# A change to a kernel

A Trainium2 kernel in Tile. Each change is traced through the code before it is run; then its result is given, and at the end why.

## The inputs

From the reference program:

~~~python
D_MODEL = 1024
BATCH = 1
SEQ = 512
DEPTH = 2
N_MIXERS = 2
SSM_GROUP = 16
SSM_GROUPS = D_MODEL // SSM_GROUP
SSM_STATE = 64
CONV_WIDTH = 3
FFN_HIDDEN = ((8 * D_MODEL + 3 * 256 - 1) // (3 * 256)) * 256
N_SSM_LAYERS = (DEPTH + 1) // 2
N_CONV_LAYERS = DEPTH // 2
RMS_EPS = 1e-6
DT_MIN = 1e-3
DT_MAX = 1e-1
N_ATTN_LAYERS = (DEPTH + 1) // 2
N_HGRN_LAYERS = DEPTH // 2
ATTN_HEAD_DIM = 64
ATTN_HEADS = D_MODEL // ATTN_HEAD_DIM
DILATED_PATTERNS = ((128, 1), (512, 4), (2048, 16))
N_GROUPS = len(DILATED_PATTERNS)
ROPE_THETA = 10000.0
HGRN_EXPAND = 128
HGRN_HEADS = D_MODEL // HGRN_EXPAND
HGRN_DK = HGRN_EXPAND
HGRN_DV = D_MODEL // HGRN_HEADS
HGRN_CHUNK = 64
D_FF = 4 * D_MODEL
LN_EPS = 1e-5
DEEPNORM_ALPHA = (2 * DEPTH) ** 0.25
DEEPNORM_BETA = (8 * DEPTH) ** -0.25
F32 = jnp.float32
_drawn_inputs = setup_inputs
def setup_inputs(seed=0):
    out = dict(first_inputs(seed))
    for name, value in second_inputs(seed + 1).items():
        if name != "x":
            out[name + "_2"] = value
    return out
def setup_inputs(seed=0):
    import zlib
    import numpy as np
    out = dict(_drawn_inputs(seed))
    spreads = {}
    factors = {'norm1_g': 4.498,
     'norm2_g': 6.319,
     'b_ada': 2.91,
     'ssm_a_re': 64.0,
     'ssm_a_im': 47.384,
     'ssm_log_step': 55.64,
     'ssm_b_re': 64.0,
     'ssm_b_im': 64.0,
     'ssm_c_re': 64.0,
     'ssm_c_im': 64.0,
     'final_g': 2.819,
     'hgrn_norm_g_2': 24.077,
     'lb_logits_2': 8.0}
    for name, (base, spread) in spreads.items():
        noise = np.random.default_rng([zlib.crc32(name.encode()), seed]).standard_normal(out[name].shape)
        drawn = base * np.exp(spread * noise) if base else spread * noise
        out[name] = __import__('jax').numpy.asarray(drawn.astype(out[name].dtype))
    for name, factor in factors.items():
        out[name] = (out[name] * factor).astype(out[name].dtype)
    return out
~~~

## The kernel

This version passes the check below. Parts that the changes do not touch are left out, as marked.

~~~python
# ... lines 1 to 4 stand in the diff
from concourse import mybir
from concourse._compat import with_exitstack
F32 = mybir.dt.float32
R32 = mybir.dt.float32r
I32 = mybir.dt.int32
AF = mybir.ActivationFunctionType
OP = mybir.AluOpType
PSUM = bass.MemoryType.PSUM
S = 512
D = 1024
KT = 8
RMS_EPS = 1e-6
LN_EPS = 1e-5
MAGIC = 12582912.0
def dap(t, off, pat):
    return bass.AP(tensor=t.tensor, offset=t.offset + off, ap=pat)
def make_consts():
    import numpy as np
    f = np.float32
    ident = np.eye(128, dtype=f)
    p = np.arange(128)
    one = np.ones((128, 1), f)
    ct = {
        "ident": ident,
        "sw": np.roll(ident, 64, axis=1),
        "sws": np.roll(ident, 64, axis=1) * np.where(p < 64, -1.0, 1.0).astype(f)[:, None],
        "sg": np.where(p < 64, -1.0, 1.0).astype(f)[:, None],
        "gs": np.where(p < 64, 1.0, -1.0).astype(f)[:, None],
        "hpi": one * f(math.pi / 2),
        "cm": one * (np.arange(64) != 0).astype(f)[None],
        "ci": one * np.arange(64, dtype=f)[None],
# ... lines 36 to 44 left out
    ct["m1"] = np.concatenate([prev, cur], 1)
    ct["m23"] = np.concatenate([cur, p3], 1)
# ... lines 47 to 51 left out
    ct["rst"] = one * (np.arange(512) % 64 != 0).astype(f)[None]
    offs, cols, o = {}, [], 0
    for k, v in ct.items():
        offs[k] = (o, v.shape[1])
        cols.append(v)
        o += v.shape[1]
    return np.ascontiguousarray(np.concatenate(cols, 1).astype(f)), offs
def make_rope():
    import numpy as np
# ... lines 61 to 63 left out
    ang = np.arange(S, dtype=f)[None, :] * inv[:, None]
# ... lines 65 to 69 left out
ROPE_ARR = make_rope()
VROWS0 = [("c", 8), ("norm1_g", 16), ("b_ada", 96)]
VROWS1 = [("norm2_g", 16), ("final_g", 8), ("conv_w", 24), ("hgrn_norm_g_2", 8), ("lb_logits_2", 16)]
VROWS2 = [("ln_mix_g_2", 16), ("ln_mix_b_2", 16), ("ln_ffn_g_2", 16), ("ln_ffn_b_2", 16)]
@with_exitstack
def body(ctx, tc, a, out, dbg=None, stop=None):
    nc = tc.nc
    V, A, P, T = nc.vector, nc.scalar, nc.gpsimd, nc.tensor
    const = ctx.enter_context(tc.tile_pool(name="const", bufs=1))
    act_p = ctx.enter_context(tc.tile_pool(name="act", bufs=1))
    raw_p = ctx.enter_context(tc.tile_pool(name="raw", bufs=3))
# ... lines 81 to 83 left out
    def psum(**cfg):
        es = stack()
        pool = es.enter_context(tc.tile_pool(name="ps_" + "_".join(cfg), bufs=1, space=PSUM, reuse_waits="tile"))
        for k, v in cfg.items():
            pools[k] = (pool, v)
        return es
    def pst(tag, shape=(128, 512)):
        pool, n = pools[tag]
        return pool.tile(list(shape), F32, name="ps_" + tag, tag="ps_" + tag, bufs=n)
    cmap = {}
    def load_consts(pool, first, last, eng=nc.scalar, **kw):
        o0 = CONST_OFF[first][0]
        o1 = sum(CONST_OFF[last])
# ... lines 97 to 101 left out
    def C(n):
        return cmap[n]
    xT = act_p.tile([128, KT, S], F32, name="xT")
    hhi = hlo = None
# ... lines 106 to 120 left out
    for i, nm in enumerate(("ssm_a_re", "ssm_a_im")):
# ... lines 122 to 130 left out
    for i, nm in enumerate(("ssm_b_re", "ssm_b_im")):
# ... lines 132 to 134 left out
        for nm, r in rows:
            eng.dma_start(rt[o:o + r, :], dap(a[nm], 0, [[128, r], [1, 128]]))
            o += r
    def rows_to_cols(rt, rows, i, tag="t"):
        n = sum(r for _, r in rows)
        pt = pst(tag)
# ... lines 141 to 144 left out
        for nm, r in rows:
# ... lines 146 to 148 left out
    for i, nm in enumerate(("ssm_c_re", "ssm_c_im")):
        nc.gpsimd.dma_start(crow[:, :, i, :], dap(a[nm], 0, [[64, 128], [64 * 128, 8], [1, 64]]))
    nc.gpsimd.dma_start(drow, dap(a["ssm_d"], 0, [[0, 128], [16, 64], [1, 16]]))
    ident = C("ident")
# ... lines 153 to 157 left out
    def load_x():
        for i, xt in enumerate(xtok):
            for j in range(2):
                pt = pst("x" if j else "t")
# ... lines 162 to 164 left out
    def load_raw(W, k0, nk, c0, ncol, M):
        raw = raw_p.tile([128, nk, ncol], F32, name="raw", tag="raw")
        nc.sync.dma_start(raw, dap(W, k0 * 128 * M + c0, [[M, 128], [128 * M, nk], [1, ncol]]))
        return raw
    mods = const.tile([128, 2, 48], F32, name="mods")
    def ada_pe(layer, m0, m1):
        for b in range(m0 // 2, m1 // 2):
            raw = raw_p.tile([128, 8, 256], F32, name="raw", tag="raw")
# ... lines 173 to 178 left out
            pt = pst("x")
# ... lines 180 to 185 left out
        for _ in range(n):
            if fillers:
                fillers.pop(0)()
    def ada_dve(layer, m0, m1):
        def one(b):
            def go():
                raw = raw_p.tile([128, 8, 256], F32, name="raw", tag="raw")
                nc.sync.dma_start(raw, dap(a["w_ada"], layer * D * 6 * D + b * 256, [[6 * D, 128], [128 * 6 * D, 8], [1, 256]]))
                acc = tm.tile([128, 256], F32, name="ada_acc", tag="ada_acc")
                V.tensor_scalar(acc, raw[:, 0, :], c_act[:, 0:1], None, op0=OP.mult)
                for k in range(1, 8):
                    V.scalar_tensor_tensor(acc, raw[:, k, :], c_act[:, k:k + 1], acc, op0=OP.mult, op1=OP.add)
                pt = pst("st")
                for s in range(2):
                    T.matmul(pt[:, s:s + 1], acc[:, s * 128:(s + 1) * 128], ones[:, 0:1], start=True, stop=True)
                o = layer * 48 + 2 * b
                V.tensor_tensor(mods[:, layer, 2 * b:2 * b + 2], pt[:, 0:2], VC["b_ada"][:, o:o + 2], op=OP.add)
            return go
        fillers.extend(one(b) for b in range(m0 // 2, m1 // 2))
# ... lines 205 to 211 left out
    def rstd_bc(ssum, ts, eps, inv=None, tag="st"):
        t0, n = ts
        nt = n // 128
        pt = pst(tag)
# ... lines 216 to 224 left out
        V.tensor_tensor(t, r, r, op=OP.mult)
        V.scalar_tensor_tensor(t, t, -0.5, v, op0=OP.mult, op1=OP.mult)
        V.scalar_tensor_tensor(r, t, 1.5, r, op0=OP.add, op1=OP.mult)
# ... lines 228 to 231 left out
    def accum_sq(ssum, m, ts, src):
        t0, n = ts
        dst = ssum[:, t0:t0 + n]
# ... lines 235 to 240 left out
    def split(hi, lo, src):
        A.copy(hi, src)
        V.tensor_tensor(lo, src, hi.bitcast(F32), op=OP.subtract)
# ... lines 244 to 248 left out
    def s5():
        rows_to_cols(vrow0, VROWS0, 0)
        A.activation(c_act, VC["c"], AF.Silu)
        def tiny(nm, n=64, pool=p1):
            return pool.tile([128, n], F32, name=nm)
        pt = pst("t")
# ... lines 255 to 300 left out
        A.activation(cs, ab, AF.Sin, scale=-1.0, bias=C("hpi"))
# ... lines 302 to 339 left out
        def swap(dst, src, eng=V):
# ... lines 341 to 368 left out
        V.tensor_scalar(th8, th, 8.0, None, op0=OP.mult)
# ... lines 370 to 409 left out
        def out_tables(f):
            g = slice(8 * f, 8 * f + 8)
            ft = pp.tile([128, 8, 8, 16], F32, name="ft", bufs=2)
            for i in range(2):
# ... lines 414 to 416 left out
                P.tensor_tensor(fi, c1[:, gs, None, :].to_broadcast([128, 4, 8, 16]), bc(pre_, slice(1, 9), gs), op=OP.mult)
                P.tensor_tensor(ft2, c2[:, gs, None, :].to_broadcast([128, 4, 8, 16]), bc(pim_, slice(1, 9), gs), op=OP.mult)
# ... lines 419 to 427 left out
        ssum = p1.tile([128, S], F32, name="w1t", tag="w1t", bufs=1)
        for k in range(KT):
            accum_sq(ssum, k, (0, S), xT[:, k, :])
        rb = rstd_bc(ssum, (0, S), RMS_EPS, tag="t")
        rbs = pp.tile([128, S], F32, name="rbs")
        A.copy(rbs, rb)
        ph1.close()
        psB.close()
        psC = psum(sD=1, sE=1, sF=1)
        hp_ = ctx.enter_context(tc.tile_pool(name="hh", bufs=1, side="right", reuse_waits="tile"))
        nonlocal hhi, hlo
        hhi = hp_.tile([128, KT, S], R32, name="hhi")
        hlo = hp_.tile([128, KT, S], R32, name="hlo")
        ps2 = pre.enter_context(tc.tile_pool(name="pre2", bufs=2, reuse_waits="tile"))
        def fg(x):
            return x.rearrange("p g c -> p (g c)")
        def rot(dst, src, sr, cr, op):
            rb_ = ps2.tile([128, 8, 64], F32, name="rb", bufs=1)
            tt(rb_, src, sr)
            q = pst("sB", (128, 8, 64))
            T.matmul(fg(q), C("sws"), fg(rb_), start=True, stop=True)
            tt(dst, src, cr)
            tt(dst, dst, q, op)
        def slab(f):
            g = slice(8 * f, 8 * f + 8)
# ... lines 453 to 455 left out
            A.activation(hf, hf, AF.Identity, bias=mod(0, 0)[:, f:f + 1])
            hc = ps2.tile([64, 8, 8, 16], F32, name="hc", bufs=1)
            for j in range(2):
                p = pst("sF" if j else "sA", (64, 4, 8, 16))
                for i in range(4):
                    T.transpose(p[:, i].rearrange("p g h -> p (g h)"), h[:, :, 7 - (4 * j + i)], ident)
                A.copy(hc[:, :, 4 * j:4 * j + 4, :].rearrange("p g l h -> p l g h"), p)
            ang, rn = (ps2.tile([128, 8, 64], F32, name=nm, bufs=1) for nm in ("ang", "rn"))
            sr, cr = (ps2.tile([128, 8, 64], F32, name=nm) for nm in ("sr", "cr"))
            tt(ang, w8[:, g][:, :, None].to_broadcast([128, 8, 64]), C("ci")[:, None, :].to_broadcast([128, 8, 64]))
            V.tensor_scalar(rn, ang, MAGIC, None, op0=OP.add)
            V.scalar_tensor_tensor(ang, rn, -MAGIC, ang, op0=OP.add, op1=OP.subtract)
            A.activation(sr, ang, AF.Sin, scale=-6.2831845)
            A.activation(rn, ang, AF.Abs)
            A.activation(cr, rn, AF.Sin, scale=-6.2831845, bias=C("hpi"))
            d0 = ps2.tile([128, 8, 64], F32, name="d0", bufs=1)
            P.tensor_tensor(d0, r8[:, g][:, :, None].to_broadcast([128, 8, 64]),
                            C("cm")[:, None, :].to_broadcast([128, 8, 64]), op=OP.mult)
            p = pst("sE", (128, 8, 64))
            for i in range(8):
                T.transpose(p[:, i, :], hc[:, i].rearrange("p l h -> p (l h)"), ident[0:64, 0:64])
            U = ps2.tile([128, 8, 64], F32, name="U", bufs=3)
            A.copy(U, p)
            yield
            p = pst("sB", (128, 8, 64))
# ... lines 481 to 487 left out
            rot(sp[:, :, 1:65], v, sr, cr, OP.subtract)
            yield
            ft = Ft[f]
            Y = ps2.tile([64, 8, 8, 16], F32, name="Y", bufs=1)
            for j in range(2):
                p = pst("sC", (64, 4, 8, 16))
                for i in range(4):
                    gi = 4 * j + i
                    T.matmul(p[:, i], U[:, gi, :], TT[:, :, 8 * f + gi, :], start=True, stop=False)
                    T.matmul(p[:, i], sp[:, gi, 0:64], ft[:, gi], start=False, stop=True)
                A.copy(Y[:, :, 4 * j:4 * j + 4, :].rearrange("p l g h -> p g l h"), p)
            p = pst("sD", (128, 8, 64))
            for l in range(8):
                T.transpose(p[:, l, :], Y[:, l].rearrange("p g h -> p (g h)"), ident[0:64, 0:64])
            y = ps2.tile([128, S], F32, name="y", bufs=1)
            A.activation(y.rearrange("p (c l) -> p l c", l=8), p, AF.Gelu_apprx_tanh)
            split(hhi[:, f, :], hlo[:, f, :], y)
            if f + 2 < 8:
                out_tables(f + 2)
            if stop == "s5":
                nc.sync.dma_start(dbg[:, f, :], y)
            yield
        pipeline([slab(f) for f in range(8)], 3)
        return psC
    psC = s5()
    psC.close()
# ... lines 514 to 520 stand in the diff
    if stop == "s5":
        return
    sm = ctx.enter_context(tc.tile_pool(name="sm", bufs=2, reuse_waits="tile"))
    wsp = ctx.enter_context(tc.tile_pool(name="wsp", bufs=3, reuse_waits="tile"))
    mixs = stack()
# ... lines 526 to 534 stand in the diff
        for k in range(0, nk, st):
            sl = slice(k, min(nk, k + st))
# ... lines 537 to 542 stand in the diff
        ps = pst("mm")
        cs = slice(sub * 128, sub * 128 + 128)
        for k in range(nk):
            h, l = xh[:, kx + k, t0:t0 + n], xl[:, kx + k, t0:t0 + n]
            T.matmul(ps[:, 0:n], hi[:, k, cs], h, start=(k == 0), stop=False)
            T.matmul(ps[:, 0:n], hi[:, k, cs], l, start=False, stop=False)
            T.matmul(ps[:, 0:n], lo[:, k, cs], h, start=False, stop=(k == nk - 1))
        return ps[:, 0:n]
    def run(blocks, xh, xl, kx, nk, k0=0, first=0, halves=HALF):
        if first:
            ld = [load(W, M, k0, nk, c0) for W, M, c0, _ in blocks[:first]]
            for ts in halves:
                for (W, M, c0, cb), w in zip(blocks[:first], ld):
                    for s in range(2):
                        cb(s, mm(w, s, xh, xl, kx, nk, ts), ts)
        for W, M, c0, cb in blocks[first:]:
            w = load(W, M, k0, nk, c0)
            pump()
            for s in range(2):
                cb(s, mm(w, s, xh, xl, kx, nk, FULL[0]), FULL[0])
    def chunks(nkt):
        sizes = [6] * ((nkt - 4) // 6)
        while sum(sizes) < nkt:
            sizes.append(4)
        assert sum(sizes) == nkt
        return [(sum(sizes[:i]), n) for i, n in enumerate(sizes)]
    def out_gemm(W, off, src, nkt, upd, done, feed=None):
        ch = chunks(nkt)
        W = dap(W, off, [[1, 1]])
        nch = len(ch)
        def part(c):
            k0, nk = ch[c]
            xh, xl, kx = src(c)
            last = c == nch - 1
            if not last:
                for b in range(4):
                    w = load(W, D, k0, nk, b * 256)
                    for s in range(2):
                        upd(2 * b + s, mm(w, s, xh, xl, kx, nk, FULL[0]), FULL[0], c, last)
            else:
                ld = [load(W, D, k0, nk, b * 512, 512) for b in range(2)]
                for ts in HALF:
                    for m in range(8):
                        upd(m, mm(ld[m // 4], m % 4, xh, xl, kx, nk, ts), ts, c, last)
                    done(ts)
        return ch, part
    def upd_gate(gcol, ssum):
        def upd(m, ps, ts, c, last):
            t0, n = ts
            x = xT[:, m, t0:t0 + n]
            V.scalar_tensor_tensor(x, ps, gcol[:, m:m + 1], x, op0=OP.mult, op1=OP.add)
            if last:
                accum_sq(ssum, m, ts, x)
        return upd
    def rms_to_h(gcol, shcol, ssum, ts, eps=RMS_EPS):
        t0, n = ts
        sl = slice(t0, t0 + n)
        rb = rstd_bc(ssum, ts, eps)
        for k in range(KT):
            t = sm.tile([128, n], F32, name="nt", tag="nt")
            V.scalar_tensor_tensor(t, xT[:, k, sl], gcol[:, k:k + 1], rb, op0=OP.mult, op1=OP.mult)
            A.activation(hhi[:, k, sl], t, AF.Identity, bias=shcol[:, k:k + 1])
            V.scalar_tensor_tensor(hlo[:, k, sl], t, shcol[:, k:k + 1], hhi[:, k, sl].bitcast(F32),
                                   op0=OP.add, op1=OP.subtract)
    def dump(nm):
        if stop == nm:
# ... lines 609 to 611 left out
    def ffn(w_in, w_in_off, w_out, w_out_off, F, gated, upd, done):
        Min = 2 * F if gated else F
        Wi = dap(w_in, w_in_off, [[1, 1]])
        hid = {}
        ch, part = out_gemm(w_out, w_out_off, lambda c: (hid[c][0], hid[c][1], 0), F // 128, upd, done)
        def up(c, first):
            k0, nk = ch[c]
            hi = hid_p.tile([128, 6, S], R32, name="hidh", tag="hidh")
            lo = hid_p.tile([128, 6, S], R32, name="hidl", tag="hidl")
            hid[c] = (hi, lo)
            blocks = []
            b = 0
            while b < nk:
                nb = min(2, nk - b)
                if gated:
# ... lines 627 to 631 left out
                    def cb_u(s, ps, ts, sil=sil, b=b):
                        sl = slice(ts[0], ts[0] + ts[1])
                        t = sil.pop((s, ts))
                        V.tensor_tensor(t, t, ps, op=OP.mult)
                        split(hi[:, b + s, sl], lo[:, b + s, sl], t)
                    blocks.append(((k0 + b) * 128, nb, cb_g))
                    blocks.append((F + (k0 + b) * 128, nb, cb_u))
                else:
                    def cb(s, ps, ts, b=b):
                        sl = slice(ts[0], ts[0] + ts[1])
# ... lines 642 to 648 left out
            ld = [load(Wi, Min, 0, 8, c0, nb * 128) for c0, nb, _ in blocks[:nf]]
# ... lines 650 to 677 left out
    def mix_add(m, ts, t):
        t0, n = ts
# ... lines 680 to 709 left out
    hid_p = tm = main.enter_context(tc.tile_pool(name="hid", bufs=2, reuse_waits="tile"))
    for ts in HALF:
# ... lines 712 to 722 left out
    def conv_blocks(Wc):
        st = {}
        def cb_c(s, ps, ts):
            t = tm.tile([128, ts[1]], F32, name="silu", tag="silu", bufs=4)
            A.copy(t, ps)
            st["c", s, ts] = t
        def mk_v(b):
            def cb_v(s, ps, ts):
                if (b, s) not in st:
                    cv = cv_p.tile([128, 2 + S], F32, name="cv", bufs=3)
                    V.memset(cv[:, 0:2], 0.0)
                    st[b, s] = cv
                V.tensor_tensor(st[b, s][:, 2 + ts[0]:2 + ts[0] + ts[1]], st.pop(("c", s, ts)), ps, op=OP.mult)
            return cb_v
        def mk_b(b):
            def cb_b(s, ps, ts):
                m = 2 * b + s
                if m % 4 == 0:
                    hid[m // 4] = tuple(hid_p.tile([128, 6, S], R32, name=n, tag=n) for n in ("hidh", "hidl"))
                hi, lo = hid[m // 4]
                cv = st.pop((b, s))
                t = cv_p.tile([128, S], F32, name="cvt")
                A.activation(t, cv[:, 2:2 + S], AF.Identity, scale=cw[:, 16 + m:17 + m])
                V.scalar_tensor_tensor(t, cv[:, 1:1 + S], cw[:, 8 + m:9 + m], t, op0=OP.mult, op1=OP.add)
                V.scalar_tensor_tensor(t, cv[:, 0:S], cw[:, m:m + 1], t, op0=OP.mult, op1=OP.add)
                V.tensor_tensor(t, t, ps, op=OP.mult)
                split(hi[:, m % 4, :], lo[:, m % 4, :], t)
            return cb_b
        bl = []
        for b in range(4):
            bl += [(Wc, 3 * D, D + b * 256, cb_c), (Wc, 3 * D, 2 * D + b * 256, mk_v(b)), (Wc, 3 * D, b * 256, mk_b(b))]
        return bl
    run(conv_blocks(dap(a["conv_w_in"], 0, [[1, 1]])), hhi, hlo, 0, 8, first=2)
    pump(len(fillers))
    ch, part = out_gemm(a["conv_w_out"], 0, lambda c: (hid[c][0], hid[c][1], 0), 8, upd_gate(mod(1, 2), ss2),
                        lambda ts: rms_to_h(gain[1, 4], mod(1, 3), ss2, ts))
    for c in range(2):
        part(c)
# ... lines 761 to 763 left out
    def final_rms(ts):
        t0, n = ts
        sl = slice(t0, t0 + n)
        rb = rstd_bc(ss3, ts, RMS_EPS)
        for k in range(KT):
            V.scalar_tensor_tensor(xT[:, k, sl], xT[:, k, sl], VC["final_g"][:, k:k + 1], rb, op0=OP.mult, op1=OP.mult)
            split(hhi[:, k, sl], hlo[:, k, sl], xT[:, k, sl])
    ffn(a["w_ffn_in"], D * 2 * FH, a["w_ffn_out"], FH * D, FH, True, upd_gate(mod(1, 5), ss3), final_rms)
    main.close()
# ... lines 773 to 775 left out
    def upd_deep(zsum, ncall):
        cnt = {}
        def upd(m, ps, ts, c, last):
            t0, n = ts
            sl = slice(t0, t0 + n)
            x = xT[:, m, sl]
# ... lines 782 to 785 left out
            if last:
                if m == 0:
                    V.tensor_copy(zsum[:, sl], x)
                else:
                    V.tensor_tensor(zsum[:, sl], zsum[:, sl], x, op=OP.add)
        return upd
    def layer_norm(gcol, bcol, zsum, ssq, ts, to_h=True):
        t0, n = ts
        sl = slice(t0, t0 + n)
        nt = n // 128
        pt = pst("st")
        for j in range(nt):
            T.matmul(pt[:, j:j + 1], zsum[:, t0 + j * 128:t0 + (j + 1) * 128], inv_d, start=True, stop=True)
        mu = sm.tile([128, 4], F32, name="ln_mu", tag="ln_mu")
        V.tensor_copy(mu[:, 0:nt], pt[:, 0:nt])
        mb = pst("st")
        for j in range(nt):
            T.matmul(mb[:, j * 128:(j + 1) * 128], mu[:, j:j + 1].to_broadcast([128, 128]), ident, start=True, stop=True)
        for k in range(KT):
            V.tensor_tensor(xT[:, k, sl], xT[:, k, sl], mb[:, 0:n], op=OP.subtract)
            accum_sq(ssq, k, ts, xT[:, k, sl])
        rb = rstd_bc(ssq, ts, LN_EPS)
        for k in range(KT):
            x = xT[:, k, sl]
            V.scalar_tensor_tensor(x, x, gcol[:, k:k + 1], rb, op0=OP.mult, op1=OP.mult)
            if to_h:
                A.activation(hhi[:, k, sl], x, AF.Identity, bias=bcol[:, k:k + 1])
                V.scalar_tensor_tensor(hlo[:, k, sl], x, bcol[:, k:k + 1], hhi[:, k, sl].bitcast(F32),
                                       op0=OP.add, op1=OP.subtract)
            A.activation(x, x, AF.Identity, bias=bcol[:, k:k + 1])
    def vcol(nm, layer):
        return VC[nm][:, 8 * layer:8 * layer + 8]
    at = stack()
    ap_ = at.enter_context(tc.tile_pool(name="at", bufs=2, reuse_waits="tile"))
    load_consts(ap_, "m1", "selB", bufs=1)
    rope = ap_.tile([128, 2, S], F32, name="rope", bufs=1)
    nc.scalar.dma_start(rope, a["rope"])
    DA = 3 * 3 * D
    Wa = dap(a["attn_w_in_2"], 0, [[1, 1]])
    zs, zq = new_ssum(), new_ssum()
    upd_a = upd_deep(zs, 4)
# ... lines 827 to 944 stand in the diff
            V.tensor_tensor(e2, mst2[:, :, :, 0], mx, op=OP.subtract)
            A.activation(e1, e1, AF.Exp, scale=0.125)
            A.activation(e2, e2, AF.Exp, scale=0.125)
            V.tensor_tensor(z, e1, pm[:, :, :, 1], op=OP.mult)
            V.tensor_tensor(f2, e2, mst2[:, :, :, 1], op=OP.mult)
            V.tensor_tensor(z, z, f2, op=OP.add)
# ... lines 951 to 959 stand in the diff
            f1 = sm8("jf1")
            V.tensor_copy(f1, pf)
# ... lines 962 to 996 stand in the diff
    m2 = stack()
    hid_p = tm = m2.enter_context(tc.tile_pool(name="hid2", bufs=2, reuse_waits="tile"))
    FF = a["ffn_w_up_2"].shape[2]
    zs, zq = new_ssum(), new_ssum()
    ffn(a["ffn_w_up_2"], 0, a["ffn_w_down_2"], 0, FF, False, upd_deep(zs, 0),
        lambda ts, zs=zs, zq=zq: layer_norm(vcol("ln_ffn_g_2", 0), vcol("ln_ffn_b_2", 0), zs, zq, ts))
    if dump("ffnb0"):
        return
    m2.close()
    hg = stack()
    hp = hg.enter_context(tc.tile_pool(name="hg", bufs=2, reuse_waits="tile"))
    hid_p = hg.enter_context(tc.tile_pool(name="hid3", bufs=1, reuse_waits="tile"))
    Wh = dap(a["hgrn_w_in_2"], 0, [[1, 1]])
    lbc = const.tile([128, 8], F32, name="lbc")
    olb = const.tile([128, 8], F32, name="olb")
    lt = VC["lb_logits_2"]
    lm = hp.tile([128, 8], F32, name="lm", bufs=1)
    le = hp.tile([128, 2, 8], F32, name="le", bufs=1)
    V.tensor_tensor(lm, lt[:, 0:8], lt[:, 8:16], op=OP.max)
    for i in range(2):
        V.tensor_tensor(le[:, i], lt[:, 8 * i:8 * i + 8], lm, op=OP.subtract)
    A.activation(le, le, AF.Exp)
    V.tensor_tensor(lm, le[:, 0], le[:, 1], op=OP.add)
    V.reciprocal(lm, lm)
    V.tensor_tensor(lbc, le[:, 1], lm, op=OP.mult)
    V.tensor_tensor(olb, le[:, 0], lm, op=OP.mult)
    inv_k = const.tile([128, 1], F32, name="inv_k")
    V.memset(inv_k, 1.0 / 128)
    aT = []
    for i in range(2):
        t = hp.tile([128, 4, 128], F32, name=f"aT{i}", bufs=1)
        P.memset(t, 0.0)
        aT.append(t)
    load_consts(hp, "tri", "rst", bufs=1)
    tri = C("tri").bitcast(I32)
    rst = C("rst")
    hid = {}
    psG.close()
    psG = psum(mm=3, ka=2, ho=1, kv=1, st=1)
    def hgrn_pair(b, first):
        wq = load(Wh, 3 * D, 0, 8, b * 256)
        wf = load(Wh, 3 * D, 0, 8, D + b * 256)
        w2 = lambda nm, **k: hp.tile([128, 2, S], F32, name=nm, **k)
        qs, ke, sg = w2("hq"), w2("hk"), w2("hsg", bufs=1)
        for ts in (HALF if first else FULL):
            sl = slice(ts[0], ts[0] + ts[1])
            for s in range(2):
                A.activation(qs[:, s, sl], mm(wq, s, hhi, hlo, 0, 8, ts), AF.Silu)
            for s in range(2):
                ps = mm(wf, s, hhi, hlo, 0, 8, ts)
                A.activation(sg[:, s, sl], ps, AF.Sigmoid)
                A.activation(ke[:, s, sl], ps, AF.Sigmoid, scale=-1.0)
        wv = load(Wh, 3 * D, 0, 8, 2 * D + b * 256)
        v = hp.tile([128, 4, 256], F32, name="hv")
        for t in range(4):
            ps = pst("mm")[:, 0:256]
            for k in range(8):
                h, l = (x[:, k, nat_tile(t)] for x in (hhi, hlo))
# ... lines 1055 to 1057 left out
            A.copy(v[:, t], ps)
        for s in range(2):
            m = 2 * b + s
            if m % 4 == 0:
                hid[m // 4] = tuple(hid_p.tile([128, 4, S], R32, name=n) for n in ("hidh", "hidl"))
            hi, lo = hid[m // 4]
            t = hp.tile([128, S], F32, name="hf")
# ... lines 1065 to 1069 left out
            ex = hp.tile([128, S], F32, name="hx")
            dec = hp.tile([128, 8], F32, name="hdec")
            A.activation(ex, bf, AF.Exp)
            A.activation(dec, bb[:, :, 63], AF.Exp)
            qd = hp.tile([128, S], F32, name="hqd")
            V.tensor_tensor(qd, qs[:, s], ex, op=OP.mult)
            ex2 = hp.tile([128, S], F32, name="hx")
            A.activation(ex2, bf, AF.Exp, scale=-1.0)
            V.tensor_scalar(ke[:, s], ke[:, s], olb[:, m:m + 1], None, op0=OP.mult)
            kd = hp.tile([128, S], F32, name="hkd", bufs=1)
            V.tensor_tensor(kd, ke[:, s], ex2, op=OP.mult)
            ex3 = hp.tile([128, 8, 64], F32, name="hx")
            V.tensor_tensor(ex3, bb[:, :, 63:64].to_broadcast([128, 8, 64]), bb, op=OP.subtract)
            A.activation(ex3, ex3, AF.Exp)
            kk = ex3.rearrange("p c i -> p (c i)")
            V.tensor_tensor(kk, kk, ke[:, s], op=OP.mult)
            kps = pst("ka", (128, 4, 128))
            for t_ in range(4):
                T.transpose(kps[:, t_], kk[:, nat_tile(t_)], ident)
            kt = hp.tile([128, 4, 128], F32, name="hkt", bufs=1)
            A.copy(kt, kps)
            aps = pst("ka", (128, 4, 128))
            for t_ in range(4):
                T.matmul(aps[:, t_], kd[:, nat_tile(t_)], qd[:, nat_tile(t_)], start=True, stop=True)
# ... lines 1094 to 1097 left out
            st = None
            for c in range(8):
                t_, hf = c // 2, c % 2
                rows = slice(64 * hf, 64 * hf + 64)
# ... lines 1102 to 1105 left out
                if c < 7:
# ... lines 1107 to 1113 left out
                    st = ns
# ... lines 1115 to 1122 left out
    ch, part = out_gemm(a["hgrn_w_out_2"], 0, lambda c: (hid[c][0], hid[c][1], 0), 8, upd_deep(zs2, 0),
# ... lines 1124 to 1129 left out
    psG = psum(mm=5, st=3)
# ... lines 1131 to 1135 left out
    hid_p = tm = m3.enter_context(tc.tile_pool(name="hid4", bufs=2, reuse_waits="tile"))
# ... lines 1137 to 1155 left out
def kernel(**inputs):
# ... lines 1157 to 1161 left out
    for name in _INS:
        v = _np.ascontiguousarray(inputs[name])
        arrays[f"in_{name}_dram"] = v
        args[name] = nc.dram_tensor(f"in_{name}_dram", v.shape, mybir.dt.from_np(v.dtype), kind="ExternalInput").ap()
    arrays["in_consts_dram"] = CONST_ARR
    args["consts"] = nc.dram_tensor("in_consts_dram", CONST_ARR.shape, F32, kind="ExternalInput").ap()
    arrays["in_rope_dram"] = ROPE_ARR
    args["rope"] = nc.dram_tensor("in_rope_dram", ROPE_ARR.shape, F32, kind="ExternalInput").ap()
# ... lines 1170 to 1174 left out
~~~

## The check

Each version is built for the chip and then run in the instruction-level simulator with its race detector on. The run must end, and the outputs must be finite and agree with the reference within bounds. A version can fail by a data race, a semaphore race, a deadlock, NaN or inf, wrong values, a read of memory that it has not written, or a refusal by the build. The simulator fills memory that was never written with NaN and refuses most reads of bytes that still belong to an earlier tile. Tile gives a tile its slot at its first write; tiles of one tag take their slots in the order in which the code first writes them, while other ready work may be reordered; a deadlock over slots is found when the kernel is built.

## Change 1, to the kernel above

~~~diff
--- before.py
+++ after.py
@@ -1,4 +1,5 @@
 import math
+from collections import defaultdict
 from contextlib import ExitStack
 import concourse.bass as bass
 import concourse.tile as tile
@@ -514,7 +515,7 @@
     psA.close()
     psG = psum(mm=5, st=3)
     for i, rows in enumerate((VROWS1, VROWS2)):
-        rt = const.tile([128, 128], F32, name="vrow")
+        rt = raw_p.tile([128, 8, 256], F32, name="raw", tag="raw")[:, 0, 0:128]
         load_rows(rt, rows, nc.gpsimd)
         rows_to_cols(rt, rows, i + 1, "st")
     pre.close()
@@ -526,9 +527,7 @@
     tm = mixs.enter_context(tc.tile_pool(name="mixp", bufs=2, reuse_waits="tile"))
     FULL = [(0, S)]
     HALF = [(0, 256), (256, 256)]
-    def load(W, M, k0, nk, c0, ncol=256):
-        raw = raw_p.tile([128, nk, ncol], F32, name="raw", tag="raw")
-        nc.sync.dma_start(raw, dap(W, k0 * 128 * M + c0, [[M, 128], [128 * M, nk], [1, ncol]]))
+    def split_w(raw, nk, ncol):
         hi = wsp.tile([128, nk, ncol], R32, name="whi", tag="whi")
         lo = wsp.tile([128, nk, ncol], R32, name="wlo", tag="wlo")
         st = max(1, min(nk, 1024 // ncol))
@@ -537,6 +536,8 @@
             A.copy(hi[:, sl], raw[:, sl])
             V.tensor_tensor(lo[:, sl], raw[:, sl], hi[:, sl].bitcast(F32), op=OP.subtract)
         return hi, lo
+    def load(W, M, k0, nk, c0, ncol=256):
+        return split_w(load_raw(W, k0, nk, c0, ncol, M), nk, ncol)
     def mm(w, sub, xh, xl, kx, nk, ts):
         hi, lo = w
         t0, n = ts
@@ -827,118 +828,142 @@
     Wao = dap(a["attn_w_out_2"], 0, [[1, 1]])
     def nat_tile(tt_):
         return slice(tt_ * 128, tt_ * 128 + 128)
-    def v_proj(g, b4):
-        w = load(Wa, DA, 0, 8, (3 * g + 2) * D + b4 * 256)
-        v = ap_.tile([128, 4, 256], F32, name="v", bufs=3)
-        for t in range(4):
-            ps = pst("mm")[:, 0:256]
-            for k in range(8):
-                if g == 0:
-                    h, l = (x[:, k, nat_tile(t)] for x in (hhi, hlo))
-                else:
-                    h, l = (x[:, k, :].rearrange("p (j r) -> p r j", r=4)[:, t, :] for x in (hhi, hlo))
-                T.matmul(ps, h, w[0][:, k], start=(k == 0), stop=False)
-                T.matmul(ps, h, w[1][:, k], start=False, stop=False)
-                T.matmul(ps, l, w[0][:, k], start=False, stop=(k == 7))
-            A.copy(v[:, t], ps)
-        return v
-    def qk_proj(g, i, b4):
-        w = load(Wa, DA, 0, 8, (3 * g + i) * D + b4 * 256)
-        res = []
-        for s in range(2):
-            ps = mm(w, s, hhi, hlo, 0, 8, FULL[0])
-            qc = ap_.tile([128, S], F32, name="qc")
+    def nat(x, t):
+        return x[:, nat_tile(t)]
+    def cls(x, t):
+        return x.rearrange("p (j r) -> p r j", r=4)[:, t, :]
+    vv, qk = {}, {}
+    def v_items(g, b4):
+        box = {}
+        def one(t):
+            def go():
+                if t == 0:
+                    box["w"] = load(Wa, DA, 0, 8, (3 * g + 2) * D + b4 * 256)
+                    vv[g, b4] = ap_.tile([128, 4, 256], F32, name="v", bufs=3)
+                hi, lo = box["w"]
+                ps = pst("mm")[:, 0:256]
+                for k in range(8):
+                    h, l = ((nat if g == 0 else cls)(x[:, k, :], t) for x in (hhi, hlo))
+                    T.matmul(ps, h, hi[:, k], start=(k == 0), stop=False)
+                    T.matmul(ps, h, lo[:, k], start=False, stop=False)
+                    T.matmul(ps, l, hi[:, k], start=False, stop=(k == 7))
+                A.copy(vv[g, b4][:, t], ps)
+            return go
+        return [one(t) for t in range(4)]
+    def qk_load(g, pr):
+        raw = raw_p.tile([128, 8, 256], F32, name="raw", tag="raw")
+        for i in range(2):
+            nc.sync.dma_start(raw[:, :, 128 * i:128 * i + 128],
+                              dap(a["attn_w_in_2"], (3 * g + i) * D + pr * 128, [[DA, 128], [128 * DA, 8], [1, 128]]))
+        return split_w(raw, 8, 256)
+    def qk_items(g, pr):
+        box = {}
+        def part(i, w, ts):
+            if i not in box:
+                box[i] = qk[g, pr, i] = ap_.tile([128, S], F32, name="qk", bufs=12)
+            t0, n = ts
+            qc = ap_.tile([128, n], F32, name="qc", tag="qc")
+            sw = ap_.tile([128, n], F32, name="qsw", tag="qsw")
+            sl = slice(t0, t0 + n)
+            ps = mm(w, i, hhi, hlo, 0, 8, ts)
             A.copy(qc, ps)
-            sw = ap_.tile([128, S], F32, name="qsw")
             for q in range(4):
                 nc.gpsimd.dma_start(sw[32 * q:32 * q + 32], qc[32 * (q ^ 1):32 * (q ^ 1) + 32])
-            t = qc
-            V.tensor_tensor(t, ps, rope[:, 0], op=OP.mult)
-            V.tensor_tensor(sw, sw, rope[:, 1], op=OP.mult)
-            q = ap_.tile([128, S], F32, name="qk", bufs=12)
-            dst = q
+            t, u = qc, sw
+            V.tensor_tensor(t, ps, rope[:, 0, sl], op=OP.mult)
+            V.tensor_tensor(u, u, rope[:, 1, sl], op=OP.mult)
+            dst = box[i][:, sl]
             if g:
-                t, sw = (x.rearrange("p (j r) -> p r j", r=4) for x in (t, sw))
-                dst = q.rearrange("p (r j) -> p r j", r=4)
-            V.tensor_tensor(dst, t, sw, op=OP.add)
-            res.append(q)
-        return res
-    def attn_batch(b4):
-        qk = {}
-        vv = {}
-        for g in range(3):
-            for i in range(2):
-                qk[g, i] = qk_proj(g, i, b4)
-            vv[g] = v_proj(g, b4)
-        ohi = ap_.tile([128, 2, S], R32, name="ohi", bufs=1)
-        olo = ap_.tile([128, 2, S], R32, name="olo", bufs=1)
-        for pr in range(2):
-            q1, k1, q2, k2, q3, k3 = (qk[g, i][pr] for g in range(3) for i in range(2))
-            mst = ap_.tile([128, 4, 2, 2], F32, name="mst")
-            mst2 = ap_.tile([128, 4, 2, 2], F32, name="mst2")
-            pvs = []
-            for hh in range(2):
+                t, u = (x.rearrange("p (j r) -> p r j", r=4) for x in (t, u))
+                dst = box[i].rearrange("p (r j) -> p r j", r=4)[:, :, t0 // 4:(t0 + n) // 4]
+            V.tensor_tensor(dst, t, u, op=OP.add)
+        def one(i):
+            def go():
+                if i == 0:
+                    box["w"] = qk_load(g, pr)
+                part(i, box["w"], FULL[0])
+            return go
+        return [one(0), one(1)], part
+    def soft_steps(pr, steps, base):
+        b = {}
+        hc0 = 128 * (pr % 2)
+        def scores(hh, u):
+            def go():
+                if "mst" not in b:
+                    b["mst"] = ap_.tile([128, 4, 2, 2], F32, name="mst")
+                    b["mst2"] = ap_.tile([128, 4, 2, 2], F32, name="mst2")
+                q1, k1, q2, k2, q3, k3 = (qk[g, pr, i] for g in range(3) for i in range(2))
                 rows = slice(64 * hh, 64 * hh + 64)
-                pv = pst("pv", (128, 8, 64))
-                for u in range(4):
-                    sc = pst("sc", (128, 2, 256))
-                    for s in range(2):
-                        t = (2 * u + s) % 4
-                        if u < 2:
-                            if t:
-                                T.matmul(sc[:, s], q1[rows, nat_tile(t)], k1[rows, (t - 1) * 128:(t + 1) * 128],
-                                         start=True, stop=True)
-                            else:
-                                T.matmul(sc[:, s, 128:256], q1[rows, nat_tile(t)], k1[rows, nat_tile(t)],
-                                         start=True, stop=True)
+                sc = pst("sc", (128, 2, 256))
+                p = ap_.tile([128, 2, 256], F32, name="p", tag="p", bufs=3)
+                stt = b["mst"] if u < 2 else b["mst2"]
+                nm = ap_.tile([128, 2], F32, name="nm", bufs=4)
+                for s in range(2):
+                    t = (2 * u + s) % 4
+                    if u < 2:
+                        if t:
+                            T.matmul(sc[:, s], q1[rows, nat_tile(t)], k1[rows, (t - 1) * 128:(t + 1) * 128],
+                                     start=True, stop=True)
                         else:
-                            T.matmul(sc[:, s, 0:128], q2[rows, nat_tile(t)], k2[rows, nat_tile(t)],
+                            T.matmul(sc[:, s, 128:256], q1[rows, nat_tile(t)], k1[rows, nat_tile(t)],
                                      start=True, stop=True)
-                            T.matmul(sc[:, s, 128:256], q3[rows, nat_tile(t)], k3[rows, nat_tile(t)],
-                                     start=True, stop=True)
-                    p = ap_.tile([128, 2, 256], F32, name="p", tag="p", bufs=2)
-                    stt = mst if u < 2 else mst2
-                    nm = ap_.tile([128, 2], F32, name="nm", bufs=4)
-                    for s in range(2):
-                        t = (2 * u + s) % 4
-                        c0 = 128 if (u < 2 and t == 0) else 0
-                        msk = C("m1") if u < 2 else C("m23")
-                        V.tensor_tensor_reduce(p[:, s, c0:256], sc[:, s, c0:256], msk[:, c0:256], 1.0, -3e38,
-                                               OP.add, OP.max, accum_out=stt[:, t, hh, 0:1])
-                        V.tensor_scalar(nm[:, s:s + 1], stt[:, t, hh, 0:1], -0.125, None, op0=OP.mult)
-                        A.activation(p[:, s, c0:256], p[:, s, c0:256], AF.Exp, scale=0.125, bias=nm[:, s:s + 1],
-                                     accum_out=stt[:, t, hh, 1:2])
-                    pt_ps = pst("pt", (128, 4, 128))
-                    pt = ap_.tile([128, 4, 128], F32, name="pt", bufs=2)
-                    for s in range(2):
-                        t = (2 * u + s) % 4
-                        for kk in range(2):
-                            if u < 2 and t == 0 and kk == 0:
-                                continue
-                            T.transpose(pt_ps[:, 2 * s + kk], p[:, s, kk * 128:kk * 128 + 128], ident)
-                    lo_ = 1 if u == 0 else 0
-                    if u % 2:
-                        A.copy(pt[:, lo_:4], pt_ps[:, lo_:4])
                     else:
-                        V.tensor_copy(pt[:, lo_:4], pt_ps[:, lo_:4])
-                    for s in range(2):
-                        t = (2 * u + s) % 4
-                        hc = slice((2 * pr + hh) * 64, (2 * pr + hh) * 64 + 64)
-                        o = pv[:, (0 if u < 2 else 4) + t]
-                        if u < 2:
-                            if t:
-                                T.matmul(o, pt[:, 2 * s], vv[0][:, t - 1, hc], start=True, stop=False)
-                            T.matmul(o, pt[:, 2 * s + 1], vv[0][:, t, hc], start=(t == 0), stop=True)
-                        else:
-                            T.matmul(o, pt[:, 2 * s], vv[1][:, t, hc], start=True, stop=False)
-                            T.matmul(o, pt[:, 2 * s + 1], vv[2][:, t, hc], start=False, stop=True)
-                pvs.append(pv)
+                        T.matmul(sc[:, s, 0:128], q2[rows, nat_tile(t)], k2[rows, nat_tile(t)],
+                                 start=True, stop=True)
+                        T.matmul(sc[:, s, 128:256], q3[rows, nat_tile(t)], k3[rows, nat_tile(t)],
+                                 start=True, stop=True)
+                for s in range(2):
+                    t = (2 * u + s) % 4
+                    c0 = 128 if (u < 2 and t == 0) else 0
+                    msk = C("m1") if u < 2 else C("m23")
+                    V.tensor_tensor_reduce(p[:, s, c0:256], sc[:, s, c0:256], msk[:, c0:256], 1.0, -3e38,
+                                           OP.add, OP.max, accum_out=stt[:, t, hh, 0:1])
+                    V.tensor_scalar(nm[:, s:s + 1], stt[:, t, hh, 0:1], -0.125, None, op0=OP.mult)
+                    A.activation(p[:, s, c0:256], p[:, s, c0:256], AF.Exp, scale=0.125, bias=nm[:, s:s + 1],
+                                 accum_out=stt[:, t, hh, 1:2])
+                b["p", hh, u] = p
+            return go
+        def transp(hh, u):
+            def go():
+                p = b.pop(("p", hh, u))
+                pt_ps = pst("pt", (128, 4, 128))
+                pt = ap_.tile([128, 4, 128], F32, name="pt", bufs=2)
+                for s in range(2):
+                    t = (2 * u + s) % 4
+                    for kk in range(2):
+                        if u < 2 and t == 0 and kk == 0:
+                            continue
+                        T.transpose(pt_ps[:, 2 * s + kk], p[:, s, kk * 128:kk * 128 + 128], ident)
+                lo_ = 1 if u == 0 else 0
+                A.copy(pt[:, lo_:4], pt_ps[:, lo_:4])
+                b["pt", hh, u] = pt
+            return go
+        def pvals(hh, u):
+            def go():
+                if u == 0:
+                    b["pv", hh] = pst("pv", (128, 8, 64))
+                pt, pv = b.pop(("pt", hh, u)), b["pv", hh]
+                for s in range(2):
+                    t = (2 * u + s) % 4
+                    hc = slice(hc0 + hh * 64, hc0 + hh * 64 + 64)
+                    o = pv[:, (0 if u < 2 else 4) + t]
+                    if u < 2:
+                        if t:
+                            T.matmul(o, pt[:, 2 * s], vv[0, pr // 2][:, t - 1, hc], start=True, stop=False)
+                        T.matmul(o, pt[:, 2 * s + 1], vv[0, pr // 2][:, t, hc], start=(t == 0), stop=True)
+                    else:
+                        T.matmul(o, pt[:, 2 * s], vv[1, pr // 2][:, t, hc], start=True, stop=False)
+                        T.matmul(o, pt[:, 2 * s + 1], vv[2, pr // 2][:, t, hc], start=False, stop=True)
+            return go
+        def sm8(nm_):
+            return ap_.tile([128, 4, 2], F32, name=nm_, bufs=1)
+        def joint1():
+            mst, mst2 = b["mst"], b["mst2"]
             pm = pst("ox", (128, 4, 2, 2))
             for r in range(4):
                 for qb in range(4):
                     T.matmul(pm[32 * qb:32 * qb + 32, r], C("selA")[:, 32 * r:32 * r + 32],
                              mst[:, qb], start=True, stop=True, tile_position=(0, 32 * qb))
-            sm8 = lambda nm_: ap_.tile([128, 4, 2], F32, name=nm_)
             mx, e1, e2, z, f2 = (sm8(n_) for n_ in ("jm", "je1", "je2", "jz", "jf2"))
             V.tensor_tensor(mx, mst2[:, :, :, 0], pm[:, :, :, 0], op=OP.max)
             V.tensor_tensor(e1, pm[:, :, :, 0], mx, op=OP.subtract)
@@ -951,9 +976,12 @@
             V.reciprocal(z, z)
             V.tensor_tensor(e1, e1, z, op=OP.mult)
             V.tensor_tensor(f2, e2, z, op=OP.mult)
-            fm = ap_.tile([128, 4, 4, 2], F32, name="fm")
+            fm = ap_.tile([128, 4, 4, 2], F32, name="fm", bufs=1)
             V.tensor_tensor(fm, e1[:, :, None, :].to_broadcast([128, 4, 4, 2]),
                             C("qbm")[:, None, :, None].to_broadcast([128, 4, 4, 2]), op=OP.mult)
+            b["fm"], b["f2"] = fm, f2
+        def joint2():
+            fm, f2 = b["fm"], b["f2"]
             pf = pst("ox", (128, 4, 2))
             for r in range(4):
                 T.matmul(pf, C("selB")[:, 128 * r:128 * r + 128], fm[:, r], start=(r == 0), stop=(r == 3))
@@ -962,35 +990,87 @@
             os1 = ap_.tile([128, 4, 2, 64], F32, name="os1", bufs=1)
             os2 = ap_.tile([128, 4, 2, 64], F32, name="os2", bufs=1)
             for hh in range(2):
-                V.tensor_tensor(os1[:, :, hh], pvs[hh][:, 0:4], f1[:, :, hh, None].to_broadcast([128, 4, 64]), op=OP.mult)
-                V.tensor_tensor(os2[:, :, hh], pvs[hh][:, 4:8], f2[:, :, hh, None].to_broadcast([128, 4, 64]), op=OP.mult)
+                pv = b["pv", hh]
+                V.tensor_tensor(os1[:, :, hh], pv[:, 0:4], f1[:, :, hh, None].to_broadcast([128, 4, 64]), op=OP.mult)
+                V.tensor_tensor(os2[:, :, hh], pv[:, 4:8], f2[:, :, hh, None].to_broadcast([128, 4, 64]), op=OP.mult)
+            b["os"] = os1, os2
+        def joint3():
+            os1, os2 = b["os"]
+            if pr % 2 == 0:
+                att["o"] = tuple(ap_.tile([128, 2, S], R32, name=n_, bufs=1) for n_ in ("ohi", "olo"))
+            ohi, olo = att["o"]
             t1, t2 = pst("ox", (128, 4, 128)), pst("ox", (128, 4, 128))
             for t in range(4):
                 T.transpose(t1[:, t], os1[:, t].rearrange("p h e -> p (h e)"), ident)
+            for t in range(4):
                 T.transpose(t2[:, t], os2[:, t].rearrange("p h e -> p (h e)"), ident)
-            o = ap_.tile([128, S], F32, name="p", tag="p", bufs=2)
+            o = os1.rearrange("p q h e -> p (q h e)")
             A.copy(o, t1.rearrange("p q t -> p (q t)"))
             V.tensor_tensor(o.rearrange("p (j r) -> p r j", r=4), o.rearrange("p (j r) -> p r j", r=4), t2, op=OP.add)
-            split(ohi[:, pr], olo[:, pr], o)
-        last = b4 == 3
-        if not last:
-            for b in range(4):
-                w = load(Wao, D, 2 * b4, 2, b * 256)
-                for s in range(2):
-                    upd_a(2 * b + s, mm(w, s, ohi, olo, 0, 2, FULL[0]), FULL[0], b4, False)
+            split(ohi[:, pr % 2], olo[:, pr % 2], o)
+        units = [(hh, u) for hh in range(2) for u in range(4)]
+        for i, (hh, u) in enumerate(units):
+            steps[base + i].append((0, scores(hh, u)))
+            steps[base + i + LT].append((1, transp(hh, u)))
+            steps[base + i + LP].append((2, pvals(hh, u)))
+        steps[base + 8].append((3, joint1))
+        steps[base + 7 + LP].append((4, joint2))
+        steps[base + 8 + LP].append((5, joint3))
+    att = {}
+    def out_items(b4):
+        box = {}
+        def one(m):
+            def go():
+                if m % 4 == 0:
+                    box["w"] = load(Wao, D, 2 * b4, 2, (m // 4) * 512, 512)
+                ohi, olo = att["o"]
+                upd_a(m, mm(box["w"], m % 4, ohi, olo, 0, 2, FULL[0]), FULL[0], b4, False)
+            return go
+        return [one(m) for m in range(8)]
+    LT, LP = 2, 3
+    NP = 8
+    psG.close()
+    psG = psum(mm=2, sc=2, pt=1, pv=2, ox=1)
+    its = [qk_items(g, 0) for g in range(3)]
+    ld = [qk_load(g, 0) for g in range(2)]
+    for ts in HALF:
+        for g in range(2):
+            for i in range(2):
+                its[g][1](i, ld[g], ts)
+    for f in its[2][0] + v_items(0, 0) + v_items(1, 0) + v_items(2, 0):
+        f()
+    steps = defaultdict(list)
+    for p in range(NP):
+        base = 8 * p
+        soft_steps(p, steps, base)
+        if p + 1 < NP:
+            q = [f for g in range(3) for f in qk_items(g, p + 1)[0]]
+            if p % 2 == 0:
+                if p:
+                    v = [v_items(g, p // 2) for g in range(3)]
+                    for st_, fs in ((0, q[0:1]), (1, v[0]), (2, q[1:3]), (3, v[1]), (4, v[2]), (5, q[3:4]),
+                                    (6, q[4:6]), (7, out_items(p // 2 - 1))):
+                        steps[base + st_].extend((-1, f) for f in fs)
+                else:
+                    for i, f in enumerate(q):
+                        steps[base + i + 1].append((-1, f))
+            else:
+                for i, f in enumerate(q):
+                    steps[base + i + 1].append((-1, f))
         else:
-            ld = [load(Wao, D, 2 * b4, 2, b * 512, 512) for b in range(2)]
-            nonlocal psG
-            psG.close()
-            psG = psum(mm=5, st=3)
-            for ts in HALF:
-                for m in range(8):
-                    upd_a(m, mm(ld[m // 4], m % 4, ohi, olo, 0, 2, ts), ts, b4, True)
-                layer_norm(vcol("ln_mix_g_2", 0), vcol("ln_mix_b_2", 0), zs, zq, ts)
+            for i, f in enumerate(out_items(NP // 2 - 2)):
+                steps[base + i].append((-1, f))
+    for st_ in range(max(steps) + 1):
+        for _, f in sorted(steps[st_], key=lambda x: x[0]):
+            f()
+    ld = [load(Wao, D, D // 128 - 2, 2, b * 512, 512) for b in range(2)]
+    ohi, olo = att["o"]
     psG.close()
-    psG = psum(mm=3, sc=2, pt=1, pv=1, ox=1)
-    for b4 in range(4):
-        attn_batch(b4)
+    psG = psum(mm=5, st=3)
+    for ts in HALF:
+        for m in range(8):
+            upd_a(m, mm(ld[m // 4], m % 4, ohi, olo, 0, 2, ts), ts, 3, True)
+        layer_norm(vcol("ln_mix_g_2", 0), vcol("ln_mix_b_2", 0), zs, zq, ts)
     at.close()
     if dump("mixb0"):
         return
~~~

### Trace

1. The hunks, in order:
   - Import of `defaultdict`.
   - `rt` for VROWS1 and VROWS2 moves from `const` ("vrow") to a slice of a `raw` tile (tag "raw", bufs 3).
   - `load` becomes `load_raw` plus `split_w` (tags "raw", "whi", "wlo").
   - `v_proj` and `qk_proj` become item lists `v_items`, `qk_load`, `qk_items` (tags "v" 3, "qk" 12, "qc", "qsw").
   - `attn_batch` becomes `soft_steps` (tags "p" 3, "pt" 2, "mst", "nm", j* and "fm" at bufs 1, "os1", "os2", "ohi", "olo"; PSUM sc, pt, pv, ox).
   - `out_items` is new, and a driver places closures in `steps`. PSUM becomes mm=2, sc=2, pt=1, pv=2, ox=1.

2. The `rt` slice. `[:, 0, 0:128]` is 128 partitions by 128 floats. VROWS1 has 16+8+24+8+16 = 72 rows and VROWS2 has 64, so both fit. Does anything read row bytes that no DMA wrote? `load_rows` writes `rt[o:o+r, :]` for every row. The transpose lines of `rows_to_cols` are left out; it sets `n` to the sum of the rows, and its caller passes the same list as before. No printed line gives a fault.

3. `load` calls `load_raw(W, k0, nk, c0, ncol, M)`; the definition is `load_raw(W, k0, nk, c0, ncol, M)`. The DMA pattern equals the removed one. `split_w` uses only `raw, nk, ncol`. Closed.

4. PSUM: 2+2+1+2+1 = 8 banks. `pv` is (128, 8, 64) fp32, 2048 bytes, one bank; the Trainium skill's PSUM page gives 8 banks of 2 KiB per partition. Each group in a `pv` bank opens with `start=True` and closes before the next one opens, so a cleared bit costs no open sum. Closed.

5. SBUF: "p" goes from 2 to 3 buffers, +2048 bytes per partition. The j* tiles and `fm` lose a buffer, and `const` loses a row tile. The whole total cannot be formed from the printed lines, and the growth is small.

6. `qk`, 12 slots. Pair p holds 6, and pair p+1 takes 6 from step 8p at the earliest (`q[0:1]` at offset 0). Pair p-1 is last read by `scores` at 8(p-1)+7 = 8p-1. The six tiles are ready by 8p+6 and pair p+1 starts scores at 8p+8. In the HALF start, `dst` takes j columns 0:64 and then 64:128 of each class, which covers the tile. Closed.

7. `v`, 3 slots. Take p=2, base 16. `v_items(0,1)` runs at step 17. `vv[0,0]` is last read by `pvals(1,1)` of pair 1 at 8+5+3 = 16. `v_items(1,1)` runs at 19 and `v_items(2,1)` at 20; the old ones are last read at 8+7+3 = 18. The new v0 is first read at 16+0+3 = 19, and v1 and v2 at 16+2+3 = 21. Closed.

8. "p" and "pt". At step i+2 `scores` (order 0) runs before `transp` (order 1), so p tiles i, i+1 and i+2 are live: 3 slots. At step i+3 `transp` makes a second `pt` before `pvals` (order 2) reads the first: 2 slots. `mst` of pair p is read by `joint1` at 8p+8, order 3, while pair p+1 makes its own at 8p+8: 2 slots. `pv` of pair p is read by `joint2` at 8p+10, and pair p+1 writes its first at 8p+11. No slot cycle appears.

9. `joint3`: `t1` and `t2` share one ox slot. All four t1 transposes come first, and `A.copy(o, t1)` needs no t2, so t2 can follow. `o` aliases `os1` and is written after the transposes read it; the tracked WAR orders that. Closed.

10. `out_items`, mid run. `att["o"]` is looked up when an item runs, not when it is made. For p=2, `out_items(0)` runs at 16+7 = 23. `joint3` of pair 1 ran at 8+11 = 19, and pair 2 rebinds `att["o"]` at 16+11 = 27. Correct. For p=4, `out_items(1)` runs at 39, between 35 and 43. For p=6, base 48, `out_items(2)` runs at 55, after pair 5's `joint3` at 40+11 = 51 and before pair 6's at 59. So batch 2 is fully added at step 55.

11. `out_items`, last trip. For p=7 the else branch runs `for i, f in enumerate(out_items(NP // 2 - 2))` with NP//2-2 = 2, base 56. Is batch 2 then issued twice? Yes: the p=6 trip takes the even branch, since 6+1 < 8, and has `(7, out_items(p // 2 - 1))` = `out_items(2)`. Batch 2 is added again at steps 56 to 63, one m per step.

12. Which tiles does that second copy read? Items m=0..3 run at 56..59 with order -1, so they still see batch 2's tiles; m=3 runs before order 5 of step 59. Then `joint3` of pair 6 runs at 48+8+3 = 59; `pr % 2 == 0`, so `att["o"]` is rebound to fresh `ohi` and `olo` (bufs=1). `split(ohi[:, 0], olo[:, 0], o)` writes half 0 only.

13. At step 60, m=4 executes `ohi, olo = att["o"]` and `mm(box["w"], 0, ohi, olo, 0, 2, FULL[0])`. The loop `for k in range(nk)` with nk=2 reads `xh[:, 0, 0:512]` and `xh[:, 1, 0:512]`. Who writes `ohi[:, 1]` of the new tile? Only pair 7's `joint3`, at 56+11 = 67. Items m=4..7 at steps 60..63 are traced before it. Dependencies follow code order, so the read cannot be made to wait for the later write; that write waits on the read instead. The new tile sits in the one slot of its tag, where half 1 still carries the previous batch's bytes, so the read meets bytes of an earlier tile. This holds on every schedule.

14. Remaining place: the tail. `load(Wao, D, D // 128 - 2, ...)` gives k0=6, correct for batch 3, and `att["o"]` is complete by step 67. `ncall` is 4 while non-final m would be called five times. The lines of `upd_deep` that might use the count are left out; the extra additions alone would change x.

15. Weighing: the duplicated `out_items(2)` is certain. Its first four items would give finite wrong sums, but those show only at the output comparison. The items at step 60 and after read `ohi[:, 1]` and `olo[:, 1]` before this tile's half is written, and the simulator refuses that during the run. The other slot counts close, and only an SBUF total that cannot be formed might stop the build earlier. The forecast is a read of memory that still holds another tile's data.

Verdict before the run: it reads memory that it has not written, or goes out of bounds (chance of passing: 3 in 100).

### Result

The version read memory that it had not written, or went out of bounds.

~~~text
RuntimeError: Attempt to read data for sbuf tensor ohi_14761 (id: 1439) accessed memory that's potentially conflicting with
  - ohi_13454 (line 1000, id: 1307)
~~~

## Trying a fix

Steps 11 to 13 found this. `ohi_14761` is pair 6's new tile, read by the second `out_items(2)` from step 60 before half 1 is written; `ohi_13454`, allocated at line 1000 in `joint3`, is an earlier holder of that slot. The last trip's `else` branch must go.

~~~diff
--- before.py
+++ after.py
@@ -1058,7 +1058,4 @@
                 for i, f in enumerate(q):
                     steps[base + i + 1].append((-1, f))
-        else:
-            for i, f in enumerate(out_items(NP // 2 - 2)):
-                steps[base + i].append((-1, f))
     for st_ in range(max(steps) + 1):
         for _, f in sorted(steps[st_], key=lambda x: x[0]):
~~~

Batch 2 is then added once, at step 55, after pair 5's `joint3` at 51 and before the rebinding at 59. Batches 0 and 1 run at 23 and 39, and batch 3 in the tail after 67, so no item sees a half-written tile. The patch adds no tile or bank, and the slot counts still close. What remains is a fault later in the run, or in left-out lines, that the stop had hidden. Chance of passing: 91 in 100.

The patched version passed the check.

The pass confirms that the second `out_items(2)` was the fault, and no later one showed; the patched version was not run on a chip. It cures the fault and gives up the output items spread over the last trip. The text before the run says that the branch "must go", which is too strong. It could also stay, with all eight items at steps 56 to 59 and the p=6 trip's `(7, out_items(p // 2 - 1))` left out for that batch.

## Why change 1 failed

The rule that decides is the check's own: the simulator refuses most reads of bytes that still belong to an earlier tile, and it refused this one. Before the change, `attn_batch` ran both `split` calls of a batch ahead of its output products, which used that call's own `ohi` and `olo`. By the code a chip would be harmed too: m=0 to 3 add batch 2 twice, and m=4 to 7 add a product of the new half 0 and a stale half 1.

The trace in hindsight. Steps 11 to 13 decided it, and their step numbers hold when recounted. Step 14 is inexact where it says that a "non-final m" is called five times: each column of every m gets five updates (three batches, one duplicate, one final) against `upd_deep(zs, 4)`, and as the final one is made in two halves, each m has six calls. The patched version has four updates per column, so that mismatch is gone too. What the count does rests on left-out lines. The doubts of steps 2 and 5 rested on left-out lines or on a total that could not be formed. The failing version got past the build, and the patched version, with the same pools and row loads, settles them for the check.

To carry over. When straight code becomes closures scheduled by step, list every work item once across all branches of the driver, and for each item that reads a shared tile which it looks up when it runs, check that its place, by step and by order within the step, lies after the last write of the parts it reads of the tile it means and before the rebinding.
